# Transformer block with latent and differential attention, Hyena mixing, convolutional FFN

A Trainium2 kernel in Tile, and a series of changes to it. Each change is traced through the code, then its result is given.

The kernel takes 512 tokens of width 1024 through a normalised input, two attention branches with gates, a Hyena mixer and a convolutional FFN with a final norm. Operands of most matrix products are split into a high and a low part, and `mm3` sums three matmuls per product into a 2 KiB PSUM bank; the eight banks are shared out as `self.PSB = dict(mm=3, at=3, o=2)`. Weights arrive by DMA in `raw` (3 slots), and ScalarE and VectorE split them into `whi` and `wlo` (4 slots each). In `ffn_down` eight PSUM tiles accumulate 22 row blocks of weights together with the residual `y`, and the tail squares, sums, scales and stores each block of 128 tokens. Dependencies recorded per tile give the waits between engines and DMAs, and a slot is reused when the last access to its tile, read or write, has finished.

## The inputs

The reference program's inputs, by name, type and shape:

~~~text
x: float32 [1, 512, 1024]
positions: int32 [1, 512]
norm_in: float32 [1, 1024]
w_in: float32 [1, 1024, 5312]
diff_lambda_q1: float32 [1, 64]
diff_lambda_k1: float32 [1, 64]
diff_lambda_q2: float32 [1, 64]
diff_lambda_k2: float32 [1, 64]
diff_subln: float32 [1, 128]
mla_q_norm: float32 [1, 384]
w_uq: float32 [1, 384, 768]
mla_kv_norm: float32 [1, 256]
w_ukv: float32 [1, 256, 1024]
w_proj_diff: float32 [1, 512, 1024]
w_proj_mla: float32 [1, 512, 1024]
w_out: float32 [1, 1024, 1024]
norm_final: float32 [1024]
c_2: float32 [1, 1024]
ctx_2: float32 [1, 256, 1024]
c_ctx_2: float32 [1024]
mod_w_2: float32 [1, 1024, 6144]
mod_b_2: float32 [1, 6144]
norm_g_2: float32 [1, 2, 1024]
final_g_2: float32 [1024]
hy_w_in_2: float32 [1, 1024, 3072]
hy_b_in_2: float32 [1, 3072]
hy_sc_w_2: float32 [1, 3, 3072]
hy_sc_b_2: float32 [1, 3072]
hy_f_w1_2: float32 [1, 33, 64]
hy_f_b1_2: float32 [1, 64]
hy_f_w2_2: float32 [1, 64, 64]
hy_f_b2_2: float32 [1, 64]
hy_f_w3_2: float32 [1, 64, 64]
hy_f_b3_2: float32 [1, 64]
hy_f_wout_2: float32 [1, 64, 2048]
hy_freq_2: float32 [1, 64]
hy_bias_2: float32 [1, 1024]
hy_w_out_2: float32 [1, 1024, 1024]
hy_b_out_2: float32 [1, 1024]
ml_w_in_2: float32 [0, 1024, 4096]
ml_conv_w_2: float32 [0, 3, 2048]
ml_conv_b_2: float32 [0, 2048]
ml_wq_2: float32 [0, 512, 4, 4]
ml_wk_2: float32 [0, 512, 4, 4]
ml_wv_2: float32 [0, 512, 4, 4]
ml_w_gate_2: float32 [0, 6144, 16]
ml_b_gate_2: float32 [0, 16]
ml_norm_w_2: float32 [0, 2048]
ml_skip_2: float32 [0, 2048]
ml_w_down_2: float32 [0, 2048, 1024]
ffn_w_up_2: float32 [1, 1024, 5632]
ffn_conv_w_2: float32 [1, 3, 3, 2816]
ffn_conv_b_2: float32 [1, 2816]
ffn_w_down_2: float32 [1, 2816, 1024]
~~~

## The kernel

This version passes the check below. Parts that the changes do not touch are left out, as marked.

~~~python
import math
from contextlib import ExitStack
from itertools import chain, islice
import numpy as np
import concourse.bass as bass
import concourse.tile as tile
from concourse import bass_utils, mybir
F32 = mybir.dt.float32
F32R = mybir.dt.float32r
I32 = mybir.dt.int32
AF = mybir.ActivationFunctionType
ALU = mybir.AluOpType
AX = mybir.AxisListType
PSUM = bass.MemoryType.PSUM
DRAM = bass.MemoryType.DRAM
P = 128
T = 512
D = 1024
NB = T // P
KD = D // P
EPS = 1e-6
MAGIC = 12582912.0
TWO_PI = 2.0 * math.pi
FFN = 2816
KF = FFN // P
CH = 256
NCH = D // CH
def _cw():
    c1 = 6.28125
    rest = TWO_PI - c1
    bits = np.array([rest], np.float32).view(np.uint32) & np.uint32(0xFFFFF000)
    c2 = float(bits.view(np.float32)[0])
    return c1, c2, float(np.float32(rest - c2))
CW1, CW2, CW3 = _cw()
MODS = (4, 4, 4, 4, 4, 4, 4, 4, 0)
PER = ((2, 1), (2, 1), (2, 1), (2, 1), (1, 1), (1, 1), (1, 1), (2, 1), (2, 1))
OUTT = ("mm", "mm", "at", "at")
O_DQ, O_DK, O_DV, O_DG = 0, 512, 1024, 1536
O_CQ, O_CKV, O_KR, O_MG = 2048, 2432, 2688, 2752
O_GD, O_GM = 3264, 4288
def weave(a, b, n):
    done = object()
    while True:
        for _ in range(n):
            if next(a, done) is done:
                yield from b
                return
            yield
        next(b, None)
        yield
class Kern:
    def __init__(self, ctx, tc, A, out, taps=None, stop=None):
        self.ctx, self.tc, self.A, self.out = ctx, tc, A, out
        self.nc = tc.nc
        self.V, self.S, self.G, self.PE = self.nc.vector, self.nc.scalar, self.nc.gpsimd, self.nc.tensor
        self.dma = self.nc.sync.dma_start
        self.n = 0
        self.taps = taps or {}
        self.stop = stop
    def nm(self, s):
        self.n += 1
        return f"{s}_{self.n}"
    def pool(self, name, space=None, side="left"):
        kw = dict(space=space) if space is not None else dict(reuse_waits="tile", side=side)
        return self.tc.tile_pool(name=name, bufs=1, **kw)
    def tap(self, name, ap):
        if name in self.taps:
            self.dma(out=self.taps[name], in_=ap)
    def pst(self, tag):
        return self.pp.tile([P, 512], F32, tag=tag, name=self.nm(tag), bufs=self.PSB[tag])
    def split(self, hi, lo, src):
        self.S.activation(hi, src, AF.Copy)
        self.V.tensor_tensor(lo, src, hi.bitcast(F32), op=ALU.subtract)
    def split_scaled(self, hi, lo, src, scale):
        self.S.activation(hi, src, AF.Copy if isinstance(scale, float) else AF.Identity, scale=scale)
        self.V.scalar_tensor_tensor(lo, src, scale, hi.bitcast(F32), op0=ALU.mult, op1=ALU.subtract)
    def raw(self, free):
        return self.wp.tile([P] + free, F32, tag="raw", name=self.nm("raw"), bufs=self.RAWB)
    def wsplit(self, raw, free):
        hi = self.wp.tile([P] + free, F32R, tag="whi", name=self.nm("whi"), bufs=self.WB)
        lo = self.wp.tile([P] + free, F32R, tag="wlo", name=self.nm("wlo"), bufs=self.WB)
        self.split(hi, lo, raw)
        return hi, lo
    def wload(self, w, r0, kt, c0, c):
# ... lines 85 to 87 left out
        while k < kt:
            m = min(per, kt - k)
            with self.tc.high_priority(self.AHEAD):
                raw = self.raw([m, c])
                self.dma(out=raw, in_=w[r0 + k * P:r0 + (k + m) * P, c0:c0 + c].rearrange("(k p) c -> p k c", p=P))
                hi, lo = self.wsplit(raw, [m, c])
            for i in range(m):
                res.append((hi[:, i, :], lo[:, i, :]))
            k += m
        return res
    def mm3(self, ps, st, mv, first, last):
        self.PE.matmul(ps, st[0], mv[0], start=first, stop=False)
        self.PE.matmul(ps, st[0], mv[1], start=False, stop=False)
        self.PE.matmul(ps, st[1], mv[0], start=False, stop=last)
    def gemm(self, ps, sts, mvs):
        n = len(sts)
        for i in range(n):
            self.mm3(ps, sts[i], mvs[i], i == 0, i == n - 1)
    @staticmethod
    def sl(pairs, a, b):
        return [(h[:, a:b], l[:, a:b]) for h, l in pairs]
    def consts(self):
        V, A = self.V, self.A
        gp = self.gp = self.ctx.enter_context(self.pool("gp"))
        self.RAWB, self.WB = 3, 4
        self.AHEAD = 60
        self.wp = self.ctx.enter_context(self.pool("wp"))
        self.pp = self.ctx.enter_context(self.pool("pp", PSUM))
        self.PSB = dict(mm=3, at=3, o=2)
        self.dp = self.ctx.enter_context(self.tc.tile_pool(name="dp", bufs=1, space=DRAM))
        self.cst = gp.tile([P, 264], F32, name="cst")
        self.ident = self.cst[:, 0:128]
        self.maskn = self.cst[:, 128:256]
        self.invf = self.cst[:, 256:257]
        self.sgn = self.cst[:, 257:258]
        self.hmd = (self.cst[:, 258:259], self.cst[:, 259:260])
        self.hmm = (self.cst[:, 260:261], self.cst[:, 261:262])
        self.ones = gp.tile([P, P], F32, name="ones")
        V.memset(self.ones, 1.0)
        self.eps = gp.tile([P, 1], F32, name="eps")
        V.memset(self.eps, EPS)
        self.cols = {}
    def columns(self, pool, groups):
        for g in groups:
            if pool:
                rows = pool.tile([P, P], F32, tag="rows", name=self.nm("rows"), bufs=2)
            else:
                rows = self.ap.tile([P, T], F32, tag="rot", name=self.nm("rows"), bufs=2)[:, 0:P]
# ... lines 136 to 144 left out
            ct = self.gp.tile([P, P], F32, name=self.nm("colt"))
# ... lines 146 to 148 left out
    def reduce_angle(self, r, kk, ang, off):
        V = self.V
        V.tensor_scalar(kk, ang, 1.0 / TWO_PI, off, op0=ALU.mult, op1=ALU.add)
        V.tensor_scalar(kk, kk, MAGIC, MAGIC, op0=ALU.add, op1=ALU.subtract)
        V.scalar_tensor_tensor(r, kk, -CW1, ang, op0=ALU.mult, op1=ALU.add)
        V.scalar_tensor_tensor(r, kk, -CW2, r, op0=ALU.mult, op1=ALU.add)
        V.scalar_tensor_tensor(r, kk, -CW3, r, op0=ALU.mult, op1=ALU.add)
        if off:
            V.tensor_scalar(r, r, TWO_PI * off, None, op0=ALU.add)
        V.tensor_scalar(r, r, 3.1415925, -3.1415925, op0=ALU.min, op1=ALU.max)
    def rope_tables(self, pool):
        V, S, ap = self.V, self.S, self.ap
        pos = ap.tile([P, T], I32, tag="ropeq", name="pos", bufs=2)
        self.dma(out=pos, in_=self.A["positions"].broadcast_to([P, T]))
        ang = ap.tile([P, T], F32, tag="ropeq", name="ang", bufs=2)
# ... lines 164 to 166 left out
        for i, off in ((0, 0.25), (1, 0.0)):
            kk = ap.tile([P, T], F32, tag="sg", name=self.nm("kk"), bufs=2)
            r = ap.tile([P, T], F32, tag="sg", name=self.nm("rr"), bufs=2)
            self.reduce_angle(r, kk, ang, off)
            t = pool.tile([P, T], F32, tag=("cos", "sin")[i], name=("cosT", "sinT")[i])
            S.activation(t, r, AF.Sin)
            if i == 1:
                V.tensor_scalar(t, t, self.sgn, None, op0=ALU.mult)
            res.append(t)
        self.cosT, self.sinT = res
    def rstd(self, pool, y, ss, n, table=False):
        w = ss.shape[-1]
        v = pool.tile([P, w], F32, tag=f"rsv{w}", name=self.nm("rsv"), bufs=2)
        self.V.tensor_scalar(v, ss, 1.0 / n, EPS, op0=ALU.mult, op1=ALU.add)
        self.newton(pool, y, v, table)
    def root(self, pool, y, v):
        V = self.V
        t = pool.tile([P, v.shape[-1]], F32, tag="root", name=self.nm("root"), bufs=2)
        self.S.activation(t, v, AF.Sqrt)
        V.reciprocal(y, t)
        cols = [slice(b, b + 1) for b in range(v.shape[-1])]
        for c in cols:
            V.tensor_scalar(t[:, c], y[:, c], y[:, c], v[:, c], op0=ALU.mult, op1=ALU.mult)
        for c in cols:
            V.tensor_scalar(y[:, c], t[:, c], -3.0, y[:, c], op0=ALU.add, op1=ALU.mult)
    def newton(self, pool, y, v, table=False):
        V = self.V
        w = v.shape[-1]
        t = pool.tile([P, w], F32, tag=f"rst{w}", name=self.nm("rst"), bufs=2)
        if table:
            self.S.activation(t, v, AF.Sqrt)
            V.reciprocal(y, t)
        else:
            V.tensor_scalar(y.bitcast(I32), v.bitcast(I32), -0.5, float(0x5F3759DF), op0=ALU.mult, op1=ALU.add)
        for _ in range(1 if table else 3):
            V.tensor_tensor(t, y, y, op=ALU.mult)
            V.scalar_tensor_tensor(t, t, -0.5, v, op0=ALU.mult, op1=ALU.mult)
            V.scalar_tensor_tensor(y, t, 1.5, y, op0=ALU.add, op1=ALU.mult)
    def front(self, p1, rp, mp):
        V, S, A, PE = self.V, self.S, self.A, self.PE
        W = A["w_in"]
        ap, sm = self.ap, self.sm
        hh = p1.tile([P, KD, T], F32R, name="hh")
        hl = p1.tile([P, KD, T], F32R, name="hl")
        self.hp = hp = [(hh[:, k, :], hl[:, k, :]) for k in range(KD)]
        ss = self.gp.tile([P, 2 * NB], F32, name="ssx")
        xs, raws = [], []
        def xload(b):
            xt = ap.tile([P, NB, 256], F32, tag=("vh", "vl")[b // 2], name=f"xt{b}", bufs=2).rearrange("p a c -> p (a c)")
            self.dma(out=xt, in_=A["x"][b * P:(b + 1) * P, :])
            xs.append(xt)
        def wraw(i):
            raw = self.raw([2, 384])
            self.dma(out=raw, in_=W[2 * i * P:(2 * i + 2) * P, O_CQ:O_CQ + 384].rearrange("(k p) c -> p k c", p=P))
            raws.append(raw)
        S.activation(ss[:, 0:1], self.eps, AF.Sqrt)
        xload(0)
        ng = [ap.tile([P, T], F32, tag="qk", name=f"ngr{i}", bufs=self.QKB)[0:1, :] for i in range(2)]
# ... lines 225 to 234 left out
        for i in range(2):
            ps = self.pst("o")
            PE.matmul(ps, self.ones[0:1, :], ng[i], start=True, stop=True)
            ngb.append(ps)
        wu = []
        cT, ctok = {}, {"cq": [], "ckv": []}
        sc = {n: sm.tile([P, NB], F32, name=f"ss_{n}") for n in ("cq", "ckv")}
        def lowrank(nme, b, wd, wu):
            ps = self.pst("mm")
            self.gemm(ps[:, 0:wd], self.sl(hp, b * P, (b + 1) * P), wu)
            c = ap.tile([P, T], F32, tag="qk", name=self.nm("ctok"), bufs=self.QKB)
            S.activation(c[:, 0:wd], ps[:, 0:wd], AF.Copy)
            junk = ap.tile([P, T], F32, tag="rot", name=self.nm("junk"), bufs=2)
            S.activation(junk[:, 0:wd], c[:, 0:wd], AF.Square, accum_out=sc[nme][:, b:b + 1])
            self.rstd(sm, sc[nme][:, b:b + 1], sc[nme][:, b:b + 1], wd)
            V.tensor_scalar(c[:, 0:wd], c[:, 0:wd], sc[nme][:, b:b + 1], None, op0=ALU.mult)
            ctok[nme].append(c)
        def block(b):
            s1 = ss[:, 2 * b:2 * b + 1]
            for i in range(2):
                junk = ap.tile([P, T], F32, tag="sg", name=self.nm("junk"), bufs=2)
                S.activation(junk, xs[b][:, i * T:(i + 1) * T], AF.Square, accum_out=ss[:, 2 * b + i:2 * b + i + 1])
            V.tensor_tensor(s1, s1, ss[:, 2 * b + 1:2 * b + 2], op=ALU.add)
            self.rstd(sm, s1, s1, D, table=True)
            for k4 in range(2):
                cs = slice(k4 * T, (k4 + 1) * T)
                V.scalar_tensor_tensor(xs[b][:, cs], xs[b][:, cs], s1, ngb[k4], op0=ALU.mult, op1=ALU.mult)
                ps = self.pst("at")
                for k in range(4):
                    PE.transpose(ps[:, k * P:(k + 1) * P], xs[b][:, (4 * k4 + k) * P:(4 * k4 + k + 1) * P], self.ident)
                ks, ts = slice(4 * k4, 4 * k4 + 4), slice(b * P, (b + 1) * P)
                self.split(hh[:, ks, ts], hl[:, ks, ts], ps.rearrange("p (k t) -> p k t", k=4))
        block(0)
# ... lines 268 to 288 left out
        for nme, wd, gname in (("ckv", 256, "mla_kv_norm"), ("cq", 384, "mla_q_norm")):
            cT[nme] = []
            for k in range(wd // P):
# ... lines 292 to 294 left out
                hi = mp.tile([P, T], F32R, name=f"{nme}h{k}")
                lo = mp.tile([P, T], F32R, name=f"{nme}l{k}")
# ... lines 297 to 299 left out
        kr = (mp.tile([P, T], F32R, name="krh"), mp.tile([P, T], F32R, name="krl"))
        self.split(kr[0], kr[1], self.rope(krp))
        self.cT, self.kr = cT, kr
    def rope(self, ps):
        V, S, G = self.V, self.S, self.G
        rot = self.ap.tile([P, T], F32, tag="rot", name=self.nm("rot"), bufs=2)
# ... lines 306 to 308 left out
        q = self.ap.tile([P, T], F32, tag="ropeq", name=self.nm("rq"), bufs=2)
# ... lines 310 to 313 left out
    def qtile(self):
        return tuple(self.ap.tile([P, T], F32R, tag="qk", name=self.nm("qk"), bufs=self.QKB) for _ in range(2))
    def softmax(self, pairs, qb, s):
        V, S = self.V, self.S
# ... lines 318 to 324 left out
        mx = self.sm.tile([P, 1], F32, tag="mx", name=self.nm("mx"), bufs=6)
        V.reduce_max(mx, ps[:, 0:w], axis=AX.X, negate=True)
        e = self.ap.tile([P, w], F32, tag=f"E{qb}", name=self.nm("E"), bufs=3)
        S.activation(e[:, 0:w], ps[:, 0:w], AF.Exp, bias=mx, scale=1.0, accum_out=s)
        return e
    def scores(self, maps, pq):
        V = self.V
        for qb in range(NB):
            w = (qb + 1) * P
            ss = self.sm.tile([P, 2], F32, tag="ss", name=self.nm("ss"), bufs=6)
            es = [self.softmax(m, qb, ss[:, i:i + 1]) for i, m in enumerate(maps)]
            rs = self.sm.tile([P, 2], F32, tag="rs", name=self.nm("rs"), bufs=6)
# ... lines 337 to 346 left out
    def weighted(self, pq, v, c0v, n):
        PE, G = self.PE, self.G
        ops = self.pst("o")
        def flip(kb):
            pt = self.pst("at")
            for qb in range(kb, NB):
                PE.transpose(pt[:, qb * P:(qb + 1) * P], pq[qb][:, kb * P:(kb + 1) * P], self.ident)
            return pt
        nxt = flip(0)
        for kb in range(NB):
# ... lines 357 to 359 left out
            hi = self.ap.tile([P, T - m0], F32R, tag=f"pth{kb}", name=self.nm("pth"))
            lo = self.ap.tile([P, T - m0], F32R, tag=f"ptl{kb}", name=self.nm("ptl"))
# ... lines 362 to 371 left out
    def silu2(self, ps):
        th = self.ap.tile([P, T], F32, tag="rot", name=self.nm("th"), bufs=2)
        self.S.activation(th, ps, AF.Tanh, scale=0.5)
        sg = self.ap.tile([P, T], F32, tag="sg", name=self.nm("sg"), bufs=2)
        self.V.scalar_tensor_tensor(sg, th, 1.0, ps, op0=ALU.add, op1=ALU.mult)
        return sg
    def values(self, sts, mvs):
        vh = self.ap.tile([P, NB, 256], F32R, tag="vh", name=self.nm("vh"), bufs=2)
        vl = self.ap.tile([P, NB, 256], F32R, tag="vl", name=self.nm("vl"), bufs=2)
# ... lines 381 to 393 left out
    def run(g):
        while True:
            try:
                next(g)
            except StopIteration as e:
                return e.value
    def gsteps(self, ps, sts, mvs):
        n = len(sts)
        for i in range(n):
            self.mm3(ps, sts[i], mvs[i], i == 0, i == n - 1)
            if i == n // 2 - 1:
                yield
    def attention_mla(self):
        V, S, G, A, PE = self.V, self.S, self.G, self.A, self.PE
        W = A["w_in"]
# ... lines 409 to 453 left out
        def finish(h, ops, og):
            ps = self.pst("mm")
            yield from self.gsteps(ps, self.wload(W, 0, KD, O_MG + h * P, P), hp)
            sg = self.silu2(ps)
            og_f = ap.tile([P, T], F32, tag="of", name=self.nm("ogf"), bufs=1)
            V.scalar_tensor_tensor(og_f, ops, 0.5, sg, op0=ALU.mult, op1=ALU.mult)
            self.split(og[h][0], og[h][1], og_f)
        return prep_v, prep, finish
    def attention_diff(self):
        V, S, G, A, PE = self.V, self.S, self.G, self.A, self.PE
        W = A["w_in"]
        hp = self.hp
        ap, sm = self.ap, self.sm
        lv = sm.tile([P, 4, 64], F32, name="lv")
# ... lines 468 to 471 left out
        ls = sm.tile([P, 2], F32, name="ls")
        V.tensor_reduce(ls, lv[:, 0:2, :], axis=AX.X, op=ALU.add)
        S.activation(ls, ls, AF.Exp)
        self.nlam = sm.tile([P, 1], F32, name="nlam")
        V.tensor_tensor(self.nlam, ls[:, 1:2], ls[:, 0:1], op=ALU.subtract)
        V.tensor_scalar(self.nlam, self.nlam, 0.8 - 0.6, None, op0=ALU.subtract)
        self.gsub = gsub = sm.tile([P, 1], F32, name="gsub")
        V.tensor_scalar(gsub, self.cols["diff_subln"], 0.5 * (1.0 - (0.8 - 0.6)), None, op0=ALU.mult)
        vals = {}
        def prep_v(h):
            if h % 2 == 0:
                vals[h // 2] = yield from self.values(hp, self.wload(W, 0, KD, O_DV + h * P, 256))
# ... lines 484 to 497 left out
        def finish(h, ops, og):
            sq = ap.tile([P, T], F32, tag="of", name=self.nm("osq"), bufs=1)
# ... lines 500 to 503 left out
            rc = sm.tile([P, NB], F32, tag="rc", name=self.nm("rc"), bufs=2)
# ... lines 505 to 517 left out
    def fdft(self, outs, x):
        for i, pr in enumerate(outs):
            ps = self.pst("at")
            for c, (m, mv) in enumerate(pr):
                self.mm3(ps[:, c * CH:(c + 1) * CH], (self.fmh[:, m, :], self.fml[:, m, :]), mv, True, True)
            self.S.activation(x[:, i].rearrange("p c n -> p (c n)"), ps, AF.Copy)
    def butterflies(self, x, t, q_im, q_re):
        V = self.V
# ... lines 526 to 533 left out
    def load_fm(self, pool):
        fr = self.raw([8, P])
        self.dma(out=fr, in_=self.A["fwd"])
        self.fmh = pool.tile([P, 8, P], F32R, name=self.nm("fmh"))
        self.fml = pool.tile([P, 8, P], F32R, name=self.nm("fml"))
        self.split(self.fmh, self.fml, fr)
    def filter_mlp(self, rp):
        V, S, G, A, PE = self.V, self.S, self.G, self.A, self.PE
        ap = self.ap
        wt = ap.tile([P, T], F32, tag="ropeq", name="fw", bufs=2)[0:64, 0:192].rearrange("p (l c) -> p l c", l=3)
# ... lines 544 to 547 left out
        cur = ap.tile([P, T], F32, tag="ropeq", name="post", bufs=2)[0:64]
        self.dma(out=cur, in_=A["post"])
        fr = self.cols["hy_freq"][0:64]
        self.h3 = [rp.tile([P, T], F32R, tag=t, name=n) for t, n in (("cos", "h3h"), ("sin", "h3l"))]
# ... lines 552 to 554 left out
        for l in range(3):
            ps = self.pst("at")
            PE.matmul(ps[0:64, :], wt[:, l, :], cur, start=True, stop=True)
            u, kk = (ap.tile([P, T], F32, tag="sg", name=self.nm("fu"), bufs=2)[0:64] for _ in range(2))
# ... lines 559 to 564 left out
    def spectrum(self, sp):
        V, S, G, A, PE = self.V, self.S, self.G, self.A, self.PE
        self.kinv = self.gp.tile([P, KD], F32, name="kinv")
# ... lines 568 to 570 left out
        def weights(c):
            wr = sp.tile([64, 2, CH], F32, tag="fwr", name=self.nm("fwr"))
            self.dma(out=wr, in_=A["hy_f_wout"].rearrange("p (d c) -> p d c", d=2)[:, :, c * CH:(c + 1) * CH])
            wh = sp.tile([P, 2 * CH], F32R, tag="fwh", name=self.nm("fwh"))
            wl = sp.tile([P, 2 * CH], F32R, tag="fwl", name=self.nm("fwl"))
            G.memset(wh[64:P, :].bitcast(F32), 0.0)
            G.memset(wl[64:P, :].bitcast(F32), 0.0)
            self.split(wh[0:64], wl[0:64], wr.rearrange("p d c -> p (d c)"))
            return wh, wl
        nxt = weights(0)
        yield
        for c in range(NCH):
            wh, wl = nxt
            dec = sp.tile([P, 4, CH], F32, tag="e", name=self.nm("dec"))
            self.dma(out=dec, in_=A["decay"][:, :, c * CH:(c + 1) * CH])
            hs = sp.tile([P, 4, 2, CH], F32, tag="hs", name=self.nm("hs"))
# ... lines 587 to 592 left out
            ab = sp.tile([P, CH], F32, tag="ab", name=self.nm("ab"))
            x = sp.tile([P, 6, 2, CH], F32, tag="fx", name=self.nm("fx"))
            for i, op in ((0, ALU.add), (1, ALU.subtract)):
                e = sp.tile([P, 4, CH], F32, tag="e", name=self.nm("e"))
                V.tensor_tensor(e, hs[:, :, 0, :], hs[:, :, 1, :], op=op)
                mv = tuple(sp.tile([P, 4, CH], F32R, tag=f"mv{q}", name=self.nm("mv")) for q in range(2))
# ... lines 599 to 619 left out
    def mod_steps(self):
        V, S, A, PE = self.V, self.S, self.A, self.PE
        cs = self.gp.tile([P, KD], F32, name="csilu")
# ... lines 623 to 625 left out
        for g in range(2):
            ps = self.pst("mm")
            V.memset(ps, 0.0)
            for k in range(KD):
# ... lines 630 to 637 left out
                if k == KD - 1:
                    row = self.ap.tile([P, 512], F32, tag="rot", name=self.nm("mrow"), bufs=2)
# ... lines 640 to 642 left out
        for g in range(8, 12):
            ps = self.pst("mm")
            for k2 in range(KD // 2):
# ... lines 646 to 655 left out
                if k2 == KD // 2 - 1:
                    acc = self.ap.tile([P, T], F32, tag="rot", name=self.nm("macc"), bufs=2)
# ... lines 658 to 664 left out
    def modulation(self, pool):
        V, S, A, PE = self.V, self.S, self.A, self.PE
        gp = self.gp
        mr = pool.tile([48, P], F32, name="mr48")
# ... lines 669 to 671 left out
        m = self.mod = gp.tile([P, 48], F32, name="modc")
# ... lines 673 to 675 left out
        self.a1 = gp.tile([P, 8], F32, name="a1")
        self.a2 = gp.tile([P, 8], F32, name="a2")
        V.scalar_tensor_tensor(self.a1, m[:, 8:16], 1.0, ng[:, 0:8], op0=ALU.add, op1=ALU.mult)
        V.scalar_tensor_tensor(self.a2, m[:, 32:40], 1.0, ng[:, 8:16], op0=ALU.add, op1=ALU.mult)
        self.g1b = gp.tile([P, 8], F32, name="g1b")
# ... lines 681 to 683 left out
        self.cc = gp.tile([P, 24], F32, name="cc")
        self.ce = gp.tile([P, 24, 2], F32, name="ce")
# ... lines 686 to 691 left out
    def gate_half(self, gx, gw, i):
        ps = self.pst("mm")
        yield from self.gsteps(ps, self.sl(gw, i * P, (i + 1) * P), self.hp)
        th = gx.tile([P, T], F32, tag="gth", name=self.nm("gth"), bufs=4)
        self.S.activation(th, ps, AF.Tanh, scale=0.5)
        return th
    def gated_part(self, th, pw, og):
        ps = self.pst("at")
        self.gemm(ps, pw, og)
        self.V.scalar_tensor_tensor(th, th, 1.0, ps, op0=ALU.add, op1=ALU.mult)
# ... lines 702 to 712 left out
    def merge(self, ogd, ogm, mg, gx, fill, early):
        V, S, G, A = self.V, self.S, self.G, self.A
# ... lines 715 to 733 left out
    def out_gemm(self, wname, mvs, evac, norm, fill=None, start=0):
        for m2 in range(start, KD // 2):
            w = self.wload(self.A[wname], 0, KD, m2 * 256, 256)
            if m2 < KD // 2 - 1:
                for i in range(2):
                    ps = self.pst("mm")
                    self.gemm(ps, self.sl(w, i * P, (i + 1) * P), mvs)
                    evac(2 * m2 + i, ps, slice(0, T))
                    if fill:
                        fill()
            else:
                pss = [self.pst("mm") for _ in range(2)]
                for hf in range(2):
                    cs = slice(hf * 256, hf * 256 + 256)
                    for i in range(2):
                        self.gemm(pss[i][:, cs], self.sl(w, i * P, (i + 1) * P), [(a[:, cs], b[:, cs]) for a, b in mvs])
                        with self.tc.high_priority(120):
                            evac(2 * m2 + i, pss[i], cs)
                    norm(hf)
    def half_gemm(self, pss, w, mvs):
        for hf in range(2):
            cs = slice(hf * 256, hf * 256 + 256)
            for i in range(2):
                self.gemm(pss[i][:, cs], self.sl(w, i * P, (i + 1) * P), [(a[:, cs], b[:, cs]) for a, b in mvs])
    def token_sums(self, sets, nb):
        ps = self.pst("at")
        o = 0
        for parts in sets:
            n = parts[0][1].shape[-1]
            for b in range(nb):
                for i, (a, by) in enumerate(parts):
                    self.PE.matmul(ps[:, o:o + n], a[:, b * P:(b + 1) * P], by, start=i == 0, stop=i == len(parts) - 1)
                o += n
        return ps[:, 0:o]
    def spread(self, dg, c, s=1.0):
        n = c.shape[-1]
        for b in range(n):
            self.V.tensor_scalar(dg[:, b * P:(b + 1) * P], self.ident, c[:, b:b + 1], s, op0=ALU.mult, op1=ALU.mult)
        ps = self.pst("o")
        self.PE.matmul(ps[:, 0:n * P], self.ones, dg[:, 0:n * P], start=True, stop=True)
        return ps[:, 0:n * P]
    def wout(self, mg, y, pool, free, fill, norm):
        V, S, G, A, PE = self.V, self.S, self.G, self.A, self.PE
# ... lines 777 to 780 left out
        by = gp.tile([P, KD, 2], F32, name="sumby")
# ... lines 782 to 784 left out
        pre = gp.tile([P, 2, NB], F32, name="presum")
        S.activation(pre[:, 0, 0:1], self.eps, AF.Sqrt)
        def evac(m, ps, cs):
            if m not in xts:
                if m % 2 == 0:
                    xs[0] = pool.tile([P, NB, 256], F32, tag="xr", name=self.nm("xr"), bufs=2)
# ... lines 791 to 803 left out
            else:
                S.activation(sqt[m % 2][:, cs], y[m][:, cs], AF.Square)
        def tail(hf):
            cs = slice(hf * 256, hf * 256 + 256)
            if hf == 0:
                s = self.token_sums([[(a, self.ones[:, 0:1])] for a in acc], NB)
                V.tensor_scalar(pre[:, 0], s[:, 0:NB], 1.0 / D, EPS, op0=ALU.mult, op1=ALU.add)
                V.tensor_scalar(pre[:, 1], s[:, NB:], 1.0 / D, None, op0=ALU.mult)
            norm(hf, self.token_sums([[(sqt[m % 2][:, cs], by[:, m]) for m in (KD - 2, KD - 1)]], 2), pre)
        self.out_gemm("w_out", mg, evac, tail, fill)
    def modulated(self, x, r, a, b, hp, us, cs):
        V, S = self.V, self.S
        for k in range(KD):
            u = us[:, k % us.shape[1], :]
            V.scalar_tensor_tensor(u, x[k][:, cs], a[:, k:k + 1], r, op0=ALU.mult, op1=ALU.mult)
            S.activation(hp[k][0][:, cs], u, AF.Identity, bias=b[:, k:k + 1])
            V.scalar_tensor_tensor(hp[k][1][:, cs], u, b[:, k:k + 1], hp[k][0][:, cs].bitcast(F32), op0=ALU.add, op1=ALU.subtract)
    def hyena(self, h, y, x1):
        V, S, G, A, PE = self.V, self.S, self.G, self.A, self.PE
        W = A["hy_w_in"]
        w3, cc = self.cols["hy_sc_w"], self.cc
        with self.pool("hy") as hy:
            xy = [hy.tile([P, T], F32, name=f"xy{k}") for k in range(KD)]
# ... lines 827 to 836 left out
            def gate(c):
                w0 = self.wload(W, 0, KD, c * CH, CH)
                for i in range(2):
                    conv(0, w0, c, i, xy[2 * c + i])
            def inputs(c):
# ... lines 842 to 848 left out
                for i in range(2):
                    u1 = conv(1, w1, c, i, hy.tile([P, T], F32, tag="u1", name=self.nm("u1")), pre[i])
                    z = conv(2, wv, c, i, hy.tile([P, T], F32, tag=f"z{i}", name=self.nm("z"), bufs=2))
# ... lines 852 to 854 left out
            def forward(c, zs):
                kf = hy.tile([P, 4, 2, CH], F32, tag="kf", name=self.nm("kf"))
                self.dma(out=kf, in_=self.kspec[c])
                zt = tuple(hy.tile([P, 4, CH], F32R, tag=f"zt{q}", name=self.nm("zt")) for q in range(2))
# ... lines 859 to 869 left out
                x = hy.tile([P, 4, 2, CH], F32, tag="X", name=self.nm("X"))
                t = hy.tile([P, 4, 2, CH], F32, tag="S", name=self.nm("S"))
                def ez(a):
                    return zt[0][:, a, :], zt[1][:, a, :]
# ... lines 874 to 876 left out
            def spectral(x, t, kf):
                g = hy.tile([P, 4, 2, CH], F32, tag="Gs", name=self.nm("Gs"))
# ... lines 879 to 886 left out
            def parts(x, par):
                hl = tuple(hy.tile([P, 4, CH], F32R, tag=f"ab{q}", name=self.nm("abhl")) for q in range(2))
                self.split(hl[0], hl[1], x[:, 2 * par:2 * par + 2].rearrange("p j c n -> p (j c) n"))
                return hl
            def inverse(c, x, zs, ab):
                yps = [self.pst("o") for _ in range(2)]
                for par in range(2):
                    abh, abl = ab if par == 0 else parts(x, par)
                    for i in range(2):
                        for q in range(4):
                            self.mm3(yps[i][:, par * CH:(par + 1) * CH],
                                     (abh[:, q, i * P:(i + 1) * P], abl[:, q, i * P:(i + 1) * P]),
                                     (ivh[:, 4 * par + q, :], ivl[:, 4 * par + q, :]), q == 0, q == 3)
# ... lines 900 to 906 left out
            def xysplit(k):
                self.split(h[k][0], h[k][1], xy[k])
                xp.append(h[k])
            before = None
            for c in range(NCH):
                zs = inputs(c)
                if c == 0:
                    x = hy.tile([P, 8, P], F32, tag="X", name="fwdraw")
                    self.dma(out=x, in_=A["fwd"])
                    self.fmh = hy.tile([P, 8, P], F32R, name="fmh2")
                    self.fml = hy.tile([P, 8, P], F32R, name="fml2")
                    self.split(self.fmh, self.fml, x)
                    ivh = hy.tile([P, 8, CH], F32R, name="ivh")
                    ivl = hy.tile([P, 8, CH], F32R, name="ivl")
                    x = hy.tile([P, 8, CH], F32, tag="Gs", name="invraw")
                    self.dma(out=x, in_=A["inv"])
                    self.split(ivh, ivl, x)
                else:
                    inverse(*before)
                if c == NCH - 1:
# ... lines 927 to 932 left out
                if c == 1:
                    x1(hy)
            for k in range(KD - 2):
                xysplit(k)
            first = [self.pst(t) for t in OUTT]
            def begin(i):
                if i % 2 == 0 and i:
                    wo.append(self.wload(A["hy_w_out"], 0, KD, i * P, 256))
                ws = self.sl(wo[i // 2], i % 2 * P, (i % 2 + 1) * P)
                for k in range(KD - 2):
                    self.mm3(first[i], ws[k], xp[k], k == 0, False)
            begin(0)
            begin(1)
# ... lines 946 to 952 left out
            for i in range(len(OUTT)):
                ws = self.sl(wo[i // 2], i % 2 * P, (i % 2 + 1) * P)
                for k in range(KD - 2, KD):
                    self.mm3(first[i], ws[k], xp[k], False, k == KD - 1)
            acc = hy.tile([P, T], F32, tag="u1", name="hacc")
            last = {}
            for m in range(KD):
                S.activation(y[m], y[m], AF.Identity, bias=self.g1b[:, m:m + 1])
            def evac(m, ps, cs):
                V.scalar_tensor_tensor(y[m][:, cs], ps[:, cs], self.g1[:, m:m + 1], y[m][:, cs], op0=ALU.mult, op1=ALU.add)
                if m == 0:
                    dst = acc
                elif m < KD - 2:
                    dst = hy.tile([P, T], F32, tag="u0", name=self.nm("sq"))
                else:
                    if m not in last:
                        last[m] = hy.tile([P, T], F32, tag=f"z{m % 2}", name=self.nm("sql"), bufs=2)
                    dst = last[m]
                S.activation(dst[:, cs], y[m][:, cs], AF.Square)
                if 0 < m < KD - 2:
                    G.tensor_tensor(acc, acc, dst, op=ALU.add)
            for m in range(len(OUTT)):
                evac(m, first[m], slice(0, T))
            us = hy.tile([P, 4, 2, CH], F32, tag="Gs", name="us").rearrange("p a b c -> p (a b) c")
            dg = hy.tile([P, 4, 2, CH], F32, tag="S", name="dg").rearrange("p a b c -> p (a b) c")
            rc, pre = (hy.tile([P, NB], F32, name=n) for n in ("hrc", "hpre"))
            v = hy.tile([P, 2], F32, name="hv")
            def norm(hf):
                cs = slice(hf * 256, hf * 256 + 256)
                bs = slice(2 * hf, 2 * hf + 2)
                r = rc[:, bs]
                if hf == 0:
                    V.tensor_scalar(pre, self.token_sums([[(acc, self.ones[:, 0:1])]], NB), 1.0 / D, EPS, op0=ALU.mult, op1=ALU.add)
                s = self.token_sums([[(last[m][:, cs], self.ones[:, 0:1]) for m in (KD - 2, KD - 1)]], 2)
                with self.tc.high_priority(120):
                    V.scalar_tensor_tensor(v, s, 1.0 / D, pre[:, bs], op0=ALU.mult, op1=ALU.add)
                    self.root(hy, r, v)
                    r = self.spread(dg[:, hf], r, -0.5)
                self.modulated(y, r, self.a2, self.sh2, h, us[:, 4 * hf:4 * hf + 4], cs)
            self.out_gemm("hy_w_out", xp, evac, norm, start=len(OUTT) // 2)
    def ffn_up(self, h2, gated, fd):
        V, S, G, A = self.V, self.S, self.G, self.A
        W = A["ffn_w_up"]
        f0, f1, bc = self.cols["fc0"], self.cols["fc1"], self.cols["ffn_conv_b"]
        def wc(tap, m):
            return f0[:, tap * KF + m:tap * KF + m + 1] if tap < 5 else f1[:, (tap - 5) * KF + m:(tap - 5) * KF + m + 1]
        for m2 in range(KF // 2):
            wg = self.wload(W, 0, KD, FFN + m2 * 256, 256)
            wa = self.wload(W, 0, KD, m2 * 256, 256)
            pre = [None, None]
            if m2 == 0:
                pre = [self.pst("mm") for _ in range(2)]
                self.half_gemm(pre, wg, h2)
            for i in range(2):
                m = 2 * m2 + i
                pg = pre[i]
                if pg is None:
                    pg = self.pst("mm")
                    self.gemm(pg, self.sl(wg, i * P, (i + 1) * P), h2)
                acc = fd.tile([P, T], F32, tag="fo", name=self.nm("facc"), bufs=3)
                S.activation(acc, pg, AF.Identity, bias=bc[:, m:m + 1], scale=wc(4, m))
                a3 = acc.rearrange("p (r c) -> p r c", c=64)
                p3 = pg.rearrange("p (r c) -> p r c", c=64)
                for tap in range(9):
                    if tap == 4:
                        continue
                    dr, dc = tap // 3 - 1, tap % 3 - 1
                    ro = slice(max(0, -dr), 8 - max(0, dr))
                    ri = slice(max(0, dr), 8 - max(0, -dr))
                    co = slice(max(0, -dc), 64 - max(0, dc))
                    ci = slice(max(0, dc), 64 - max(0, -dc))
                    V.scalar_tensor_tensor(a3[:, ro, co], p3[:, ri, ci], wc(tap, m), a3[:, ro, co],
                                           op0=ALU.mult, op1=ALU.add)
                S.activation(acc, acc, AF.Silu)
                pa = self.pst("at")
                self.gemm(pa, self.sl(wa, i * P, (i + 1) * P), h2)
                V.tensor_tensor(acc, acc, pa, op=ALU.mult)
                self.split(gated[m][0], gated[m][1], acc)
    def down_consts(self, fd):
        A = self.A
        self.g2 = fd.tile([P, D], F32, name="g2b")
        self.fg = fd.tile([P, D], F32, name="fgb")
        self.dma(out=self.g2, in_=self.modrow[10:12, :].rearrange("(o a) b -> o (a b)", o=1).broadcast_to([P, D]))
        self.dma(out=self.fg, in_=A["mod_b"][:, 5 * D:6 * D].broadcast_to([P, D]))
        self.G.tensor_tensor(self.g2, self.g2, self.fg, op=ALU.add)
        self.dma(out=self.fg, in_=A["final_g"].broadcast_to([P, D]))
    def ffn_down(self, gated, y, fd):
        V, S, G, A, PE = self.V, self.S, self.G, self.A, self.PE
        W = A["ffn_w_down"]
        g2, fg = self.g2, self.fg
        tags = ["mm"] * 3 + ["at"] * 3 + ["o"] * 2
        pss = [self.pst(t) for t in tags]
        for k2 in range(KF // 2):
            ws = []
            for n in range(2):
                with self.tc.high_priority(self.AHEAD):
                    raw = self.raw([2, T])
                    self.dma(out=raw, in_=W[k2 * 256:(k2 + 1) * 256, n * T:(n + 1) * T].rearrange("(k p) c -> p k c", p=P))
                    V.tensor_tensor(raw, raw, g2[:, None, n * T:(n + 1) * T].broadcast_to([P, 2, T]), op=ALU.mult)
                    hi, lo = self.wsplit(raw, [2, T])
                ws.append([(hi[:, kk], lo[:, kk]) for kk in range(2)])
            for b in range(NB):
                for kk in range(2):
                    k = 2 * k2 + kk
                    for n in range(2):
                        st = (gated[k][0][:, b * P:(b + 1) * P], gated[k][1][:, b * P:(b + 1) * P])
                        self.mm3(pss[2 * b + n], st, ws[n][kk], k == 0, k == KF - 1)
                if k2 == 0:
                    for k in range(KD):
                        o = (k % 4) * P
                        PE.matmul(pss[2 * b + k // 4][:, o:o + P], y[k][:, b * P:(b + 1) * P], self.ident,
                                  start=False, stop=False)
        for b in range(NB):
            ss = fd.tile([P, 2], F32, tag="fss", name=self.nm("fss"), bufs=2)
            for n in range(2):
                junk = fd.tile([P, T], F32, tag="fj", name=self.nm("fj"))
                S.activation(junk, pss[2 * b + n], AF.Square, accum_out=ss[:, n:n + 1])
            V.tensor_tensor(ss[:, 0:1], ss[:, 0:1], ss[:, 1:2], op=ALU.add)
            self.rstd(fd, ss[:, 0:1], ss[:, 0:1], D, table=True)
            for n in range(2):
                cs = slice(n * T, (n + 1) * T)
                o = fd.tile([P, T], F32, tag="fo", name=self.nm("fo"), bufs=3)
                V.scalar_tensor_tensor(o, pss[2 * b + n], ss[:, 0:1], fg[:, cs], op0=ALU.mult, op1=ALU.mult)
                self.dma(out=self.out[b * P:(b + 1) * P, cs], in_=o)
    def build(self):
        V, S, G = self.V, self.S, self.G
        self.consts()
        self.kspec = [self.dp.tile([P, 4, 2, CH], F32, name=f"kspec{c}") for c in range(NCH)]
        self.modrow = self.dp.tile([12, 512], F32, name="modrow")
# ... lines 1082 to 1084 left out
        ogm = [tuple(om.tile([P, T], F32R, tag=f"om{q}{k}", name=f"om{q}{k}") for q in "hl") for k in range(4)]
# ... lines 1086 to 1088 left out
        with self.pool("ap") as self.ap:
# ... lines 1090 to 1095 left out
            def prep(n):
                if n < 4:
                    yield from chain(pv_m(n), prep_m(n))
                elif n < 8:
                    yield from chain(pv_d(n - 4), prep_d(n - 4))
            def finish(n):
                if n >= 0:
                    ops = self.heads_out.pop(n)
                    yield from fin_m(n, ops, ogm) if n < 4 else fin_d(n - 4, ops, ogd)
            def mods(k):
                for _ in range(k):
                    next(ms, None)
                    yield
# ... lines 1109 to 1115 left out
            for n in range(9):
                if n == 4:
                    mcm.close()
                    od = tmp.enter_context(self.pool("od", side="right"))
                    ogd = [(od.tile([P, T], F32R, name=f"odh{k}"), od.tile([P, T], F32R, name=f"odl{k}")) for k in range(4)]
# ... lines 1121 to 1130 left out
                if n >= 7:
                    work = chain(work, gt if n == 8 else islice(gt, 5))
                side = mods(MODS[n])
                if n == 7:
# ... lines 1135 to 1155 left out
        mg = [(mgp.tile([P, T], F32R, name=f"mgh{k}"), mgp.tile([P, T], F32R, name=f"mgl{k}")) for k in range(KD)]
        sg = self.spectrum(sp)
        def fill(n=1):
            for _ in range(n):
                next(sg, None)
# ... lines 1161 to 1164 left out
        y = [yp.tile([P, T], F32, name=f"y{k}") for k in range(KD)]
# ... lines 1166 to 1168 left out
        ga = gp.tile([P, KD], F32, name="ga")
        V.tensor_tensor(ga, gf, self.a1, op=ALU.mult)
        v1, r1, r12 = (gp.tile([P, NB], F32, name=n) for n in ("v1", "r1", "r12"))
        scr = []
        def norm1(hf, s, pre):
            if not scr:
                for _ in sg:
                    pass
                scr.append(sp.tile([P, 6, 2, CH], F32, tag="fx", name="scr").rearrange("p a b c -> p (a b) c"))
# ... lines 1178 to 1186 left out
        free = [om.tile([P, T], F32, tag=f"om{q}{k}", name=f"free{q}{k}") for k in range(4) for q in "hl"]
# ... lines 1188 to 1192 left out
        def x1(pool):
            rb = pool.tile([P, T], F32, tag="u0", name="r1b")
            S.activation(rb, self.spread(rb, r1), AF.Copy)
            for k in range(KD):
                S.activation(y[k], y[k], AF.Identity, scale=gf[:, k:k + 1])
                G.tensor_tensor(y[k], y[k], rb, op=ALU.mult)
# ... lines 1199 to 1203 left out
        gated = [(gtp.tile([P, T], F32R, name=f"gth{k}"), gtp.tile([P, T], F32R, name=f"gtl{k}")) for k in range(KF)]
# ... lines 1205 to 1210 left out
def shape_constants():
# ... lines 1212 to 1218 left out
    cst[:, 256] = np.tile(invf, 4)
# ... lines 1220 to 1224 left out
    L = T
# ... lines 1226 to 1253 left out
_SKIP = ("ctx_2", "c_ctx_2")
def prepare(inputs):
    arrays = {}
    for k, v in inputs.items():
        a = np.ascontiguousarray(v)
        if k in _SKIP or k.startswith("ml_") or a.size == 0:
            continue
        arrays[f"in_{k}_dram"] = a
    for k, v in shape_constants().items():
        arrays[f"in_c_{k}_dram"] = np.ascontiguousarray(v)
    return arrays
def views(ap):
    A = {}
# ... lines 1267 to 1278 left out
    def rows(a):
        return a.rearrange("o (n p) -> (o n) p", p=P)
    def vec(a):
        return a.rearrange("(n p) -> n p", p=P)
# ... lines 1283 to 1310 left out
def build(nc, arrays, taps=None, stop=None):
    ap = {}
    for k, a in arrays.items():
        ap[k[3:-5]] = nc.dram_tensor(k, a.shape, mybir.dt.from_np(a.dtype), kind="ExternalInput").ap()
    out = nc.dram_tensor("out_0_dram", (1, T, D), F32, kind="ExternalOutput").ap()
    tp = {}
    for k, shp in (taps or {}).items():
        tp[k] = nc.dram_tensor(f"tap_{k}", shp, F32, kind="ExternalOutput").ap()
    with tile.TileContext(nc) as tc:
        with ExitStack() as ctx:
            Kern(ctx, tc, views(ap), out[0], tp, stop).build()
def kernel(**inputs):
    import concourse.bacc as _bacc
    nc = _bacc.Bacc("TRN2", target_bir_lowering=False, num_devices=1)
    arrays = prepare(inputs)
    build(nc, arrays)
    r = bass_utils.run_bass_kernel_spmd(nc, [arrays], core_ids=[0])
    return r.results[0]["out_0_dram"]
~~~

## The check

Each version is built for the chip and then run in the instruction-level simulator with its race detector on. The run must end, and the outputs must be finite and agree with the reference within bounds. A version can fail by a data race (a PSUM bank conflict among them), a semaphore race, a deadlock, NaN or inf, wrong values, a read of memory that it has not written, or a refusal by the build. The simulator fills memory that was never written with NaN and refuses most reads of bytes that still belong to an earlier tile. Tile gives a tile its slot at its first write; tiles of one tag take their slots in the order in which the code first writes them, while other ready work may be reordered; a deadlock over slots is found when the kernel is built.

## Change 1, to the kernel above

This one passes the check and is taken as given; a later change starts from it.

~~~diff
--- before.py
+++ after.py
@@ -1063,7 +1063,8 @@
                         PE.matmul(pss[2 * b + k // 4][:, o:o + P], y[k][:, b * P:(b + 1) * P], self.ident,
                                   start=False, stop=False)
         for b in range(NB):
-            ss = fd.tile([P, 2], F32, tag="fss", name=self.nm("fss"), bufs=2)
+            ss = fd.tile([P, 3], F32, tag="fss", name=self.nm("fss"), bufs=2)
+            os = []
             for n in range(2):
                 junk = fd.tile([P, T], F32, tag="fj", name=self.nm("fj"))
                 S.activation(junk, pss[2 * b + n], AF.Square, accum_out=ss[:, n:n + 1])
~~~

## Change 2, to the kernel above

~~~diff
--- before.py
+++ after.py
@@ -1036,6 +1036,7 @@
         self.dma(out=self.fg, in_=A["mod_b"][:, 5 * D:6 * D].broadcast_to([P, D]))
         self.G.tensor_tensor(self.g2, self.g2, self.fg, op=ALU.add)
         self.dma(out=self.fg, in_=A["final_g"].broadcast_to([P, D]))
+        self.G.tensor_scalar(self.fg, self.fg, -0.5, None, op0=ALU.mult)
     def ffn_down(self, gated, y, fd):
         V, S, G, A, PE = self.V, self.S, self.G, self.A, self.PE
         W = A["ffn_w_down"]
~~~

The change multiplies `self.fg` by -0.5 on GpSimd at the end of `down_consts`, after `final_g` has been loaded into it. Two things are to be checked: whether the column of `ss` that `ffn_down` multiplies with `fg` carries the factor that cancels -0.5, and whether the multiply is ordered after the `final_g` DMA and before the first read of `fg` in `ffn_down`.

`self.rstd(fd, ss[:, 0:1], ss[:, 0:1], D, table=True)` forms v = sum / D + EPS and calls `newton` with `table` set. There `V.reciprocal(y, t)` leaves y = 1/sqrt(v). The one step makes t = y·y, then t·(−0.5)·v = −0.5, then y = (−0.5 + 1.5)·y = y. Column 0 of `ss` therefore holds +1/sqrt(v), with factor +1. The output line, `V.scalar_tensor_tensor(o, pss[2 * b + n], ss[:, 0:1], fg[:, cs], op0=ALU.mult, op1=ALU.mult)`, multiplies this by an `fg` that now holds −0.5·`final_g`. Cancelling needs a factor of −2, and the column carries +1.

The new multiply reads and writes the tile that the `final_g` DMA fills, so it waits for that DMA. `ffn_down` takes the same tile in `g2, fg = self.g2, self.fg`, and VectorE's reads depend on GpSimd's write. The order holds, and the scale is present in all 4 blocks and both halves. Every element stored to `self.out` is −0.5 times what it should be.

Verdict: it gives wrong values.

Result: the version gave wrong values.

~~~text
output 0 (1, 512, 1024): relative error 1.500e+00 (under 2e-2 is asked for); farthest at (0, 333, 438): -100.53189849853516 for 201.0640106201172
~~~

## Change 3, on top of change 1

~~~diff
--- before.py
+++ after.py
@@ -179,10 +179,13 @@
         v = pool.tile([P, w], F32, tag=f"rsv{w}", name=self.nm("rsv"), bufs=2)
         self.V.tensor_scalar(v, ss, 1.0 / n, EPS, op0=ALU.mult, op1=ALU.add)
         self.newton(pool, y, v, table)
-    def root(self, pool, y, v):
+    def root(self, pool, y, v, src=None):
         V = self.V
         t = pool.tile([P, v.shape[-1]], F32, tag="root", name=self.nm("root"), bufs=2)
-        self.S.activation(t, v, AF.Sqrt)
+        if src is None:
+            self.S.activation(t, v, AF.Sqrt)
+        else:
+            self.S.activation(t, src, AF.Sqrt, bias=self.eps)
         V.reciprocal(y, t)
         cols = [slice(b, b + 1) for b in range(v.shape[-1])]
         for c in cols:
@@ -1009,7 +1012,7 @@
                 if pg is None:
                     pg = self.pst("mm")
                     self.gemm(pg, self.sl(wg, i * P, (i + 1) * P), h2)
-                acc = fd.tile([P, T], F32, tag="fo", name=self.nm("facc"), bufs=3)
+                acc = fd.tile([P, T], F32, tag="fo", name=self.nm("facc"), bufs=5)
                 S.activation(acc, pg, AF.Identity, bias=bc[:, m:m + 1], scale=wc(4, m))
                 a3 = acc.rearrange("p (r c) -> p r c", c=64)
                 p3 = pg.rearrange("p (r c) -> p r c", c=64)
@@ -1036,6 +1039,7 @@
         self.dma(out=self.fg, in_=A["mod_b"][:, 5 * D:6 * D].broadcast_to([P, D]))
         self.G.tensor_tensor(self.g2, self.g2, self.fg, op=ALU.add)
         self.dma(out=self.fg, in_=A["final_g"].broadcast_to([P, D]))
+        self.G.tensor_scalar(self.fg, self.fg, -0.5, None, op0=ALU.mult)
     def ffn_down(self, gated, y, fd):
         V, S, G, A, PE = self.V, self.S, self.G, self.A, self.PE
         W = A["ffn_w_down"]
@@ -1052,11 +1056,10 @@
                     hi, lo = self.wsplit(raw, [2, T])
                 ws.append([(hi[:, kk], lo[:, kk]) for kk in range(2)])
             for b in range(NB):
-                for kk in range(2):
+                for n, kk in ((0, 0), (0, 1), (1, 0), (1, 1)):
                     k = 2 * k2 + kk
-                    for n in range(2):
-                        st = (gated[k][0][:, b * P:(b + 1) * P], gated[k][1][:, b * P:(b + 1) * P])
-                        self.mm3(pss[2 * b + n], st, ws[n][kk], k == 0, k == KF - 1)
+                    st = (gated[k][0][:, b * P:(b + 1) * P], gated[k][1][:, b * P:(b + 1) * P])
+                    self.mm3(pss[2 * b + n], st, ws[n][kk], k == 0, k == KF - 1)
                 if k2 == 0:
                     for k in range(KD):
                         o = (k % 4) * P
@@ -1068,13 +1071,18 @@
             for n in range(2):
                 junk = fd.tile([P, T], F32, tag="fj", name=self.nm("fj"))
                 S.activation(junk, pss[2 * b + n], AF.Square, accum_out=ss[:, n:n + 1])
-            V.tensor_tensor(ss[:, 0:1], ss[:, 0:1], ss[:, 1:2], op=ALU.add)
-            self.rstd(fd, ss[:, 0:1], ss[:, 0:1], D, table=True)
-            for n in range(2):
-                cs = slice(n * T, (n + 1) * T)
-                o = fd.tile([P, T], F32, tag="fo", name=self.nm("fo"), bufs=3)
-                V.scalar_tensor_tensor(o, pss[2 * b + n], ss[:, 0:1], fg[:, cs], op0=ALU.mult, op1=ALU.mult)
-                self.dma(out=self.out[b * P:(b + 1) * P, cs], in_=o)
+                os.append(fd.tile([P, T], F32, tag="fo", name=self.nm("fo"), bufs=5))
+            V.tensor_tensor(os[1], pss[2 * b + 1], fg[:, T:], op=ALU.mult)
+            with self.tc.high_priority(20):
+                V.tensor_scalar(ss[:, 0:1], ss[:, 0:1], ss[:, 1:2], 1.0 / D, op0=ALU.add, op1=ALU.mult)
+                V.tensor_scalar(ss[:, 2:3], ss[:, 0:1], EPS, None, op0=ALU.add)
+                self.root(fd, ss[:, 1:2], ss[:, 2:3], ss[:, 0:1])
+            for n, o in enumerate(os):
+                if n == 0:
+                    V.scalar_tensor_tensor(o, pss[2 * b], ss[:, 1:2], fg[:, 0:T], op0=ALU.mult, op1=ALU.mult)
+                else:
+                    S.activation(o, o, AF.Copy, scale=ss[:, 1:2])
+                self.dma(out=self.out[b * P:(b + 1) * P, n * T:(n + 1) * T], in_=o)
     def build(self):
         V, S, G = self.V, self.S, self.G
         self.consts()
~~~

The change reworks the `ffn_down` tail to use `root` with a new `src` argument, scales `fg` by -0.5, reorders the weight matmuls and gives `fo` five buffers. Two things are to be checked: whether the factor `root` leaves in `ss[:, 1:2]` cancels the -0.5 in `fg` for both output halves, and whether five `fo` slots fit and are released with `os[1]` written before `os[0]`.

The tail sets column 0 to m = (sum0 + sum1)/D and column 2 to v = m + EPS. `root` gets `src` = column 0 and `bias=self.eps`, so t = sqrt(m + EPS) and y = 1/sqrt(v) in column 1, whose old sum has been read by then. Next t = y·y·v = 1, and y becomes (1 − 3)·y = −2/sqrt(v). Half 0 multiplies `pss[2 * b]` by this and by `fg`; half 1 forms `os[1]` with `fg`, then ScalarE scales it by the same column. In both, −2 times −0.5 is 1. In the reordered matmul loop each `n` still meets `k == 0` before `k == 1`, and the `y` matmuls still follow, so each bank opens with its start matmul.

A `fo` tile is 2 KiB, so five slots take 10 KiB. The large tiles whose size follows from the printed lines are `gated` 88 KiB, `h2` 32, `y` 16, `wp` 44 with 4 KiB slots and `fd` 20: 200 KiB, against about 208 usable by the Trainium skill's page "SBUF — State Buffer". `os[1]` is written first and takes its slot first. Each `acc` ends at its `split`, each `o` at its own DMA, and none waits for a later `fo` tile, so no circle forms.

Verdict: it passes the check.

Result: the version passed the check.

## Change 4, on top of change 3

~~~diff
--- before.py
+++ after.py
@@ -989,8 +989,8 @@
                 s = self.token_sums([[(last[m][:, cs], self.ones[:, 0:1]) for m in (KD - 2, KD - 1)]], 2)
                 with self.tc.high_priority(120):
                     V.scalar_tensor_tensor(v, s, 1.0 / D, pre[:, bs], op0=ALU.mult, op1=ALU.add)
-                    self.root(hy, r, v)
-                    r = self.spread(dg[:, hf], r, -0.5)
+                    self.newton(hy, r, v)
+                    r = self.spread(dg[:, hf], r)
                 self.modulated(y, r, self.a2, self.sh2, h, us[:, 4 * hf:4 * hf + 4], cs)
             self.out_gemm("hy_w_out", xp, evac, norm, start=len(OUTT) // 2)
     def ffn_up(self, h2, gated, fd):
~~~

The change computes `r` in the `norm` of `hyena` with `newton`, without the Sqrt table, in place of `root`, and calls `spread` with its default scale. Two things are to be checked: whether the three steps in `newton` bring `r` close enough to the inverse root of `v`, and whether the sign and size of `r` after `spread` are those that `modulated` expects.

`newton` is called with `table=False`, so the seed is the line with `float(0x5F3759DF)`, followed by three steps y = y·(1.5 − 0.5·v·y·y). `v` is at least EPS, because `pre` contains EPS. The seed's relative error is below 3.5 %, and a step turns e into about 1.5·e²: 1.8e-3, then 5e-6, then below 1e-10, under fp32 rounding. VectorE computes in fp32, with integers exact only below 2^24 (the Trainium skill, "VectorE: DVE Perf Modes"). Seed bits near 2^30 are thus rounded by tens of units, about 1e-5 relative, which the steps remove as well.

`modulated` computes `x[k][:, cs]` · `a` · `r`, so it needs +1/sqrt(v). `root` left −2/sqrt(v), and `spread` with −0.5 made that +1/sqrt(v). `newton` leaves +1/sqrt(v) directly, and the default `s=1.0` keeps it. `r` is y and `v` is a separate tile, so no step overwrites `v`. The scratch `rst2` is [P, 2] with `bufs=2`, the size of `root`'s own scratch.

Verdict: it passes the check.

Result: the version passed the check.
